# Rescheduling the convolution-output hi/lo split, the softmax max/scale order and the retention-output transposes in the forgetting-attention loop

A Trainium2 kernel in raw Bass, reviewed for correctness before it was run.

## The reference

~~~python
import jax, jax.numpy as jnp
from jax import lax
import numpy as np
D_MODEL = 1024
BATCH = 1
SEQ = 512
DEPTH = 2
DEC_BATCH = 8
DEC_SEQ = 16
PAST_LEN = 512
CHUNK = 64
MIX_WIDTH = D_MODEL
RET_HEADS = 4
RET_HEAD_DIM = 64
RET_WIDTH = RET_HEADS * RET_HEAD_DIM
FOX_HEADS = 8
FOX_HEAD_DIM = 64
FOX_WIDTH = FOX_HEADS * FOX_HEAD_DIM
CONV_DIM = MIX_WIDTH - RET_WIDTH - FOX_WIDTH
CONV_W = 3
FFN_CONV_W = 3
D_FF = 256 * ((8 * D_MODEL // 3 + 255) // 256)
FOX_QBLOCK = 128
ROPE_BASE = 10000.0
NORM_EPS = 1e-6
PROJ_SIZES = (RET_WIDTH,) * 4 + (FOX_WIDTH,) * 3 + (FOX_HEADS,) + (CONV_DIM,) * 3
PROJ_DIM = sum(PROJ_SIZES)
kernel_name = "hybrid_streaming_retention_fox_conv"
def _rms_norm(x, g):
    xf = x.astype(jnp.float32)
    y = xf * lax.rsqrt(jnp.mean(xf * xf, axis=-1, keepdims=True) + NORM_EPS)
    return (y * g.astype(jnp.float32)).astype(x.dtype)
def _head_group_norm(o, g):
    mu = jnp.mean(o, axis=-1, keepdims=True)
    d = o - mu
    return d * lax.rsqrt(jnp.mean(d * d, axis=-1, keepdims=True) + NORM_EPS) * g.astype(jnp.float32)
def _rotary(x, pos):
    half = x.shape[-1] // 2
    inv_freq = ROPE_BASE ** (-jnp.arange(half, dtype=jnp.float32) / half)
    ang = pos.astype(jnp.float32)[:, None] * inv_freq[None, :]
    cos = jnp.cos(ang)[None, :, None, :]
    sin = jnp.sin(ang)[None, :, None, :]
    xf = x.astype(jnp.float32)
    x1, x2 = xf[..., :half], xf[..., half:]
    return jnp.concatenate([x1 * cos - x2 * sin, x1 * sin + x2 * cos], axis=-1).astype(x.dtype)
def _causal_dwconv(u, hist, w):
    width = w.shape[0]
    s = u.shape[1]
    full = jnp.concatenate([hist.astype(u.dtype), u], axis=1)
    y = full[:, 0:s] * w[0]
    for j in range(1, width):
        y = y + full[:, j:j + s] * w[j]
    return y.astype(u.dtype), full[:, s:]
def _retention(q, k, v, s0):
    L = q.shape[2]
    log_g = jnp.log1p(-jnp.exp2(-5.0 - jnp.arange(RET_HEADS, dtype=jnp.float32)))
    i = jnp.arange(L, dtype=jnp.float32)
    diff = i[:, None] - i[None, :]
    decay = jnp.where(diff[None] >= 0.0,
                      jnp.exp(jnp.maximum(diff, 0.0)[None] * log_g[:, None, None]), 0.0)
    scores = jnp.einsum('bcihd,bcjhd->bchij', q, k) * decay
    o_inner = jnp.einsum('bchij,bcjhe->bcihe', scores, v)
    k_w = k * jnp.exp((L - 1.0 - i)[:, None] * log_g[None, :])[:, :, None]
    ds = jnp.einsum('bcjhd,bcjhe->bchde', k_w, v)
    g_block = jnp.exp(L * log_g)[:, None, None]
    def step(s, ds_c):
        return g_block * s + ds_c, s
    s_fin, s_prev = lax.scan(step, s0, jnp.moveaxis(ds, 1, 0))
    s_prev = jnp.moveaxis(s_prev, 0, 1)
    q_w = q * jnp.exp((i + 1.0)[:, None] * log_g[None, :])[:, :, None]
    o_cross = jnp.einsum('bcihd,bchde->bcihe', q_w, s_prev)
    return o_inner + o_cross, s_fin
def _fox_prompt(q, k, v, logf):
    b, s, h, d = q.shape
    nb = s // FOX_QBLOCK
    scale = d ** -0.5
    c_t = jnp.transpose(jnp.cumsum(logf, axis=1), (0, 2, 1))
    kpos = jnp.arange(s)
    qb = jnp.moveaxis(q.reshape(b, nb, FOX_QBLOCK, h, d), 1, 0)
    cqb = jnp.moveaxis(c_t.reshape(b, h, nb, FOX_QBLOCK), 2, 0)
    qpos = kpos.reshape(nb, FOX_QBLOCK)
    def block(args):
        qi, cqi, pi = args
        sc = jnp.einsum('bqhd,bkhd->bhqk', qi, k, preferred_element_type=jnp.float32) * scale
        sc = sc + cqi[..., None] - c_t[:, :, None, :]
        sc = jnp.where(kpos[None, :] <= pi[:, None], sc, -jnp.inf)
        p = jax.nn.softmax(sc, axis=-1)
        return jnp.einsum('bhqk,bkhd->bqhd', p.astype(v.dtype), v)
    o = lax.map(block, (qb, cqb, qpos))
    return jnp.moveaxis(o, 0, 1).reshape(b, s, h, d)
def _fox_sample(q, k, v, logf, ck, cv, clogf):
    p_len = ck.shape[1]
    n = q.shape[1]
    scale = q.shape[-1] ** -0.5
    k_all = jnp.concatenate([ck.astype(k.dtype), k], axis=1)
    v_all = jnp.concatenate([cv.astype(v.dtype), v], axis=1)
    lf_all = jnp.concatenate([clogf.astype(jnp.float32), logf], axis=1)
    c_t = jnp.transpose(jnp.cumsum(lf_all, axis=1), (0, 2, 1))
    cq = c_t[:, :, p_len:]
    sc = jnp.einsum('bqhd,bkhd->bhqk', q, k_all, preferred_element_type=jnp.float32) * scale
    sc = sc + cq[..., None] - c_t[:, :, None, :]
    mask = jnp.arange(p_len + n)[None, :] <= (p_len + jnp.arange(n))[:, None]
    sc = jnp.where(mask, sc, -jnp.inf)
    p = jax.nn.softmax(sc, axis=-1)
    return jnp.einsum('bhqk,bkhd->bqhd', p.astype(v_all.dtype), v_all)
def _layer(x, pos, hist, prm, prompt):
    (norm_mix, w_in, ret_gn_gain, fox_q_gain, fox_k_gain, fox_f_bias, conv_w,
     w_out, norm_ffn, w_gate, w_up, ffn_conv_w, w_down) = prm
    f32 = jnp.float32
    b, s, _ = x.shape
    h = _rms_norm(x, norm_mix)
    proj = h @ w_in
    split_at = np.cumsum(PROJ_SIZES)[:-1].tolist()
    rq, rk, rv, rg, fq, fk, fv, fl, cb, cc, ch = jnp.split(proj, split_at, axis=-1)
    q = _rotary(rq.reshape(b, s, RET_HEADS, RET_HEAD_DIM), pos).astype(f32)
    k = _rotary(rk.reshape(b, s, RET_HEADS, RET_HEAD_DIM), pos).astype(f32) * RET_HEAD_DIM ** -0.5
    v = rv.reshape(b, s, RET_HEADS, RET_HEAD_DIM).astype(f32)
    if prompt:
        n_c = s // CHUNK
        s0 = jnp.zeros((b, RET_HEADS, RET_HEAD_DIM, RET_HEAD_DIM), f32)
    else:
        n_c = 1
        s0 = hist[3].astype(f32)
    blk = lambda t: t.reshape(b, n_c, s // n_c, RET_HEADS, RET_HEAD_DIM)
    o_ret, ret_state = _retention(blk(q), blk(k), blk(v), s0)
    o_ret = _head_group_norm(o_ret.reshape(b, s, RET_HEADS, RET_HEAD_DIM),
                             ret_gn_gain.reshape(RET_HEADS, RET_HEAD_DIM))
    o_ret = (o_ret.reshape(b, s, RET_WIDTH) * jax.nn.silu(rg.astype(f32))).astype(x.dtype)
    fqh = _rms_norm(fq.reshape(b, s, FOX_HEADS, FOX_HEAD_DIM), fox_q_gain)
    fkh = _rms_norm(fk.reshape(b, s, FOX_HEADS, FOX_HEAD_DIM), fox_k_gain)
    fvh = fv.reshape(b, s, FOX_HEADS, FOX_HEAD_DIM)
    logf = jax.nn.log_sigmoid(fl.astype(f32) + fox_f_bias.astype(f32))
    if prompt:
        o_fox = _fox_prompt(fqh, fkh, fvh, logf)
    else:
        o_fox = _fox_sample(fqh, fkh, fvh, logf, hist[0], hist[1], hist[2])
    o_fox = o_fox.reshape(b, s, FOX_WIDTH).astype(x.dtype)
    u = cc * ch
    conv_hist = jnp.zeros((b, CONV_W - 1, CONV_DIM), u.dtype) if prompt else hist[4]
    y_conv, new_conv = _causal_dwconv(u, conv_hist, conv_w)
    o_conv = (cb * y_conv).astype(x.dtype)
    x = x + jnp.concatenate([o_ret, o_fox, o_conv], axis=-1) @ w_out
    h2 = _rms_norm(x, norm_ffn)
    gate_pre = h2 @ w_gate
    ffn_hist = jnp.zeros((b, FFN_CONV_W - 1, D_FF), gate_pre.dtype) if prompt else hist[5]
    gate_c, new_ffn = _causal_dwconv(gate_pre, ffn_hist, ffn_conv_w)
    x = x + (jax.nn.silu(gate_c) * (h2 @ w_up)) @ w_down
    return x, (fkh, fvh, logf, ret_state, new_conv, new_ffn)
def setup_inputs(seed: int = 0) -> dict:
    key = jax.random.key(seed)
    ks = jax.random.split(key, 24)
    f32 = jnp.float32
    nrm = lambda k, shape, sc: jax.random.normal(k, shape, f32) * sc
    return {
        "x_prompt": nrm(ks[0], (BATCH, SEQ, D_MODEL), 1.0),
        "x_sample": nrm(ks[1], (DEC_BATCH, DEC_SEQ, D_MODEL), 1.0),
        "cache_fox_k": nrm(ks[2], (DEPTH, DEC_BATCH, PAST_LEN, FOX_HEADS, FOX_HEAD_DIM), 1.0),
        "cache_fox_v": nrm(ks[3], (DEPTH, DEC_BATCH, PAST_LEN, FOX_HEADS, FOX_HEAD_DIM), 1.0),
        "cache_fox_logf": jax.nn.log_sigmoid(jax.random.uniform(ks[4], (DEPTH, DEC_BATCH, PAST_LEN, FOX_HEADS), f32, 1.0, 6.0)),
        "state_ret": nrm(ks[5], (DEPTH, DEC_BATCH, RET_HEADS, RET_HEAD_DIM, RET_HEAD_DIM), 0.3),
        "state_conv": nrm(ks[6], (DEPTH, DEC_BATCH, CONV_W - 1, CONV_DIM), 1.0),
        "state_ffn_conv": nrm(ks[7], (DEPTH, DEC_BATCH, FFN_CONV_W - 1, D_FF), 1.0),
        "norm_mix": 1.0 + nrm(ks[8], (DEPTH, D_MODEL), 0.02),
        "w_in": nrm(ks[9], (DEPTH, D_MODEL, PROJ_DIM), D_MODEL ** -0.5),
        "ret_gn_gain": 1.0 + nrm(ks[10], (DEPTH, RET_WIDTH), 0.02),
        "fox_q_gain": 1.0 + nrm(ks[11], (DEPTH, FOX_HEADS, FOX_HEAD_DIM), 0.02),
        "fox_k_gain": 1.0 + nrm(ks[12], (DEPTH, FOX_HEADS, FOX_HEAD_DIM), 0.02),
        "fox_f_bias": jax.random.uniform(ks[13], (DEPTH, FOX_HEADS), f32, 1.0, 6.0),
        "conv_w": nrm(ks[14], (DEPTH, CONV_W, CONV_DIM), CONV_W ** -0.5),
        "w_out": nrm(ks[15], (DEPTH, MIX_WIDTH, D_MODEL), MIX_WIDTH ** -0.5),
        "norm_ffn": 1.0 + nrm(ks[16], (DEPTH, D_MODEL), 0.02),
        "w_gate": nrm(ks[17], (DEPTH, D_MODEL, D_FF), D_MODEL ** -0.5),
        "w_up": nrm(ks[18], (DEPTH, D_MODEL, D_FF), D_MODEL ** -0.5),
        "ffn_conv_w": nrm(ks[19], (DEPTH, FFN_CONV_W, D_FF), FFN_CONV_W ** -0.5),
        "w_down": nrm(ks[20], (DEPTH, D_FF, D_MODEL), D_FF ** -0.5),
    }
def reference(x_prompt, x_sample, cache_fox_k, cache_fox_v, cache_fox_logf, state_ret,
              state_conv, state_ffn_conv, norm_mix, w_in, ret_gn_gain, fox_q_gain, fox_k_gain,
              fox_f_bias, conv_w, w_out, norm_ffn, w_gate, w_up, ffn_conv_w, w_down):
    pos_p = jnp.arange(x_prompt.shape[1], dtype=jnp.int32)
    pos_s = PAST_LEN + jnp.arange(x_sample.shape[1], dtype=jnp.int32)
    y_prompt, y_sample = x_prompt, x_sample
    p_st, s_st = [], []
    for l in range(DEPTH):
        prm = (norm_mix[l], w_in[l], ret_gn_gain[l], fox_q_gain[l], fox_k_gain[l], fox_f_bias[l],
               conv_w[l], w_out[l], norm_ffn[l], w_gate[l], w_up[l], ffn_conv_w[l], w_down[l])
        y_prompt, st = _layer(y_prompt, pos_p, None, prm, True)
        p_st.append(st)
        hist = (cache_fox_k[l], cache_fox_v[l], cache_fox_logf[l], state_ret[l],
                state_conv[l], state_ffn_conv[l])
        y_sample, st = _layer(y_sample, pos_s, hist, prm, False)
        s_st.append(st)
    stk = lambda sts, i: jnp.stack([t[i] for t in sts], axis=0)
    return (y_prompt, y_sample,
            stk(p_st, 0), stk(p_st, 1), stk(p_st, 2), stk(p_st, 3), stk(p_st, 4), stk(p_st, 5),
            stk(s_st, 0), stk(s_st, 1), stk(s_st, 2), stk(s_st, 3), stk(s_st, 4), stk(s_st, 5))
_drawn_inputs = setup_inputs
def setup_inputs(seed=0):
    import zlib
    import numpy as np
    out = dict(_drawn_inputs(seed))
    spreads = {}
    factors = {'ret_gn_gain': 6.532, 'fox_q_gain': 8.0, 'fox_k_gain': 2.873}
    for name, (base, spread) in spreads.items():
        noise = np.random.default_rng([zlib.crc32(name.encode()), seed]).standard_normal(out[name].shape)
        drawn = base * np.exp(spread * noise) if base else spread * noise
        out[name] = __import__('jax').numpy.asarray(drawn.astype(out[name].dtype))
    for name, factor in factors.items():
        out[name] = (out[name] * factor).astype(out[name].dtype)
    return out
~~~

## The kernel before

This version passed the check below.

Parts that the change does not touch are left out, as marked.

~~~python
from contextlib import ExitStack
import numpy as np
import concourse.bass as bass
from concourse import mybir
F32 = mybir.dt.float32
F32R = mybir.dt.float32r
BF16 = mybir.dt.bfloat16
ACT = mybir.ActivationFunctionType
ALU = mybir.AluOpType
X = mybir.AxisListType.X
P = 128
D = 1024
KT = D // P
SEQ, NB, NS, PAST = 512, 8, 16, 512
NTOK = SEQ + NB * NS
TT = NTOK // P
TP = SEQ // P
TS = TP
DEPTH = 2
RH, HD, FH = 4, 64, 8
RW, FW, CW = RH * HD, FH * HD, 256
DFF = 2816
PAIRS = DFF // 256
COL_FL = 4 * RW + 3 * FW
COL_CONV = COL_FL + FH
PROJ = COL_CONV + 3 * CW
EPS = 1e-6
HALF = NTOK // 2
PADDED = 2 + SEQ + NB * (NS + 2)
NY = PADDED - 2
NTAP = NB * 2 + 3
NLAST = 2 + NB * 2
NCT = 2 + DFF // P
NEG = -1e30
XT = KT + KT * NTOK
XT_PARTS = (0, 1, 2, 4, 6, KT)
HUGE = 3e38
SLOTS = 3
WARM = 11
FL, CC, CH, CB, WO, G0 = 4, 22, 24, 26, 28, 36
C0 = 2
SLABS = G0 + 4 + 6 * (PAIRS - 1) + 2
LOOP0 = G0 + 4
DLAST = SLABS - 2
EV = 16
EV_LAST = LOOP0 + EV * (PAIRS - 1)
EVENTS = EV_LAST + 2
assert SLABS % SLOTS == 0 and 6 % SLOTS == 0
CONST = {}
# ... lines 50 to 54 left out
NCONST = _at
# ... lines 56 to 130 left out
CHUNK_PARTS = ((0, 0, 3, None), (1, 0, 3, None), (0, 3, TT, None), (1, 3, TT, 0), (2, 0, 2, 1), (2, 2, TT, 2), (3, 0, 2, 3),
               (3, 2, TT, 4))
TURN_BANKS = {"rt": (5, 5, 6, 6, 7), "qT": (7, 7, 2, 2, 1), "kT": (0, 5, 6, 0, 5)}
RET_S = ((0, 1), (2, 3))
FOX_PARTS = ((1,), (2, 0), (3,))
FOX_S = ((4, 5), (6, 0))
FOX_T = (7, 3)
# ... lines 138 to 149 left out
END_BANKS = (2, 0, 7, 3, 1, 4, 7, 1, 5, 6)
TURN0_BANKS = (0, 2, 3, 4, 0, 2, 7, 1, 0, 2)
D_BANKS = (4, 5, 6, 7, 4, 5, 6, 7, 4, 5)
U_BANKS = (6, 7, 4, 5)
WINO = (("a1", "A11", "B11"), ("c1", "S1", "T1"), ("a2", "S2", "T2"), ("b1", "A12", "B21"), ("a3", "S3", "T3"),
        ("c2", "S4", "B22"), ("a4", "A22", "T4"))
WINO_BANKS = {"g": {"a": 0, "b": 1, "c": 2}, "u": {"a": 3, "b": 2, "c": 1}}
WINO_OUT = {"a1": (0, 0), "b1": (0, 0), "c1": (1, 1), "a3": (1, 1), "a2": (0, 1), "c2": (0, 1), "a4": (1, 0)}
WINO_SUMS = (("S1", 1), ("S2", 2), ("S3", 4), ("S4", 5))
RING = (2, 3, 4, 5, 6, 7, 8, 0, 1)
# ... lines 160 to 165 left out
STEPS = NB + 2
K_HOME = (0, 1, 3, 2, 4, 0, 2, 4)
V_HOME = (0, 1, 2, 3, 0, 2, 3, 0)
WO_BANKS = ((3, 1, 2, 0, 4), (5, 6, 7, 3, 1))
AHEAD = {4: 0, 5: 1, 6: 2}
AHEAD_TILES = 2
# ... lines 172 to 260 left out
def build(nc, a):
    with ExitStack() as ctx:
        sems = {}
        def sem(name):
            sems[name] = ctx.enter_context(nc.semaphore(name))
            return sems[name]
        bank = [ctx.enter_context(nc.psum_tensor(f"bank{i}", [P, 512], F32)) for i in range(8)]
        B = Banks([sem(f"full{i}") for i in range(8)], [sem(f"free{i}") for i in range(8)])
# ... lines 269 to 357 left out
        (xn, t1h, t1l, tA, n2, n1, ptr, rso, qw, pf, ps, pTs, ob) = region(
# ... lines 359 to 364 left out
            [("ps", [P, 2, 640], F32), ("pTs", [P, 2, 640], F32), ("ob", [P, 2, P], F32)])
        oc = ccs
        kcache = (kb, kx, kbo, ky, kT)
        vcache = (vb[:, 0], vx[:, :, :], vb[:, 1], vr[:, :, :])
        heads = (hs0, hs1)
        scr_p = nc.dram_tensor("scr_p", [DEPTH, FH, SEQ], F32).ap()
        scr_r = nc.dram_tensor("scr_r", [DEPTH, TT, P], F32).ap()
        scr_n = nc.dram_tensor("scr_n", [DEPTH, NB * FH, P], F32).ap()
        sums = {"S1": s1, "S2": s2, "S3": s3, "S4": s4}
        t_full = {"T1": h11, "T2": t2f, "T3": h12, "T4": h21}
        t_hi_lo = {"B11": (hhi[:, 0:4, 0:HALF], hlo[:, 0:4, 0:HALF]), "B21": (hhi[:, 4:8, 0:HALF], hlo[:, 4:8, 0:HALF]),
                   "B22": (hhi[:, 4:8, HALF:], hlo[:, 4:8, HALF:]), "T1": (t1h, t1l), "T2": (t2h, t2l),
                   "T3": (t3h, t3l), "T4": (t4h, t4l)}
        def part(hi, s):
# ... lines 379 to 387 left out
        SS, VAR, RS, FLOOR = 0, 8, 16, 24
        FSS, FVAR, FRS = (32, 176), (80, 224), (128, 272)
        GS, GM, GQ, GV, GR = 320, 340, 360, 380, 400
        NM, RSUM, REC = 420, 452, 484
        SB = 516
# ... lines 393 to 463 left out
        u_ready = sem("u_ready")
        cat_hi = sem("cat_hi")
        h_full = sem("h_full")
        cat_lo = sem("cat_lo")
        pnorm = sem("pnorm")
        q_ready = sem("q_ready")
# ... lines 470 to 485 left out
        gu_hi_end = sem("gu_hi_end")
        tap_first = sem("tap_first")
        used_index = {}
        final = {}
        def mark(first, n, key):
            for s_ in range(first, first + n - 1):
                used_index[s_] = len(used_index)
            final[first + n - 1] = key
        mark(0, 4, ("c", 0, TT - 1))
        mark(FL, 2, ("fl", 1))
        for c in range(1, 5):
            mark(C0 + 4 * c, 4, ("c", c, TT - 1))
        for first, k in ((CC, "cc_"), (CH, "ch_"), (CB, "cb_")):
            mark(first, 2, (k, 1, 1))
        for n in range(2):
            mark(WO + 4 * n, 4, ("wo", n, 4))
        mark(G0, 2, ("g", "pro", 1, 1))
        mark(G0 + 2, 2, ("u", "pro", 1, 1))
        USED0 = len(used_index)
        USED = USED0
        STORES = 11
        HIS, CATS = 9, 2
        def wait_used(eng, n, l):
            if n >= 0:
                if n in used_index:
                    eng.wait_ge(slab_used, l * USED + used_index[n] + 1)
                else:
                    B.wait_full(eng, final[n], l)
        def wait_k_stored(eng, t, l):
            half = t % 2
            eng.wait_ge(k_stored[half], l * (16 * ((TT + 1 - half) // 2)) + 16 * (t // 2 + 1))
        def slot(n):
            return n % SLOTS
        UNTIL_LOOP = [len(range(s, LOOP0, SLOTS)) for s in range(SLOTS)]
        PER_TURN = (1, 2, 2)
        LOADS = [UNTIL_LOOP[s] + PER_TURN[s] * (PAIRS - 1) + (s > 0) for s in range(SLOTS)]
        def wait_loaded(eng, n, l):
            s = slot(n)
            eng.wait_ge(raw_in[s], 16 * (l * LOADS[s] + (n // SLOTS + 1 if n < LOOP0 else LOADS[s])))
        def wait_loaded_loop(eng, j, l, it):
            if j == 5:
                eng.wait_ge(up1_in, it * 16 + 16 * (l * (PAIRS - 1) + 1))
                return
# ... lines 529 to 555 left out
        def _(sp):
# ... lines 557 to 613 left out
            for l in range(DEPTH):
# ... lines 615 to 710 left out
                load_v(l, 0)
                B.wait_full(sp, ("cb_", 1, 1), l)
                load_k(l, 1)
                load_v(l, 1)
# ... lines 715 to 717 left out
                load_k(l, 2)
                sp.wait_ge(cat_lo, l * CATS + 1)
                load_k(l, 3)
                load_v(l, 2)
# ... lines 722 to 739 left out
                for n in range(31, 34):
                    load(n, l, slab_src(n, l))
                sp.wait_ge(cat_lo, l * CATS + CATS)
                sp.dma_start(gains[:, :], one("norm_ffn").to_broadcast([P, D])).then_inc(gains_in, 16)
                for n in range(34, LOOP0):
# ... lines 745 to 794 left out
        def _(pool):
# ... lines 796 to 819 left out
            for l in range(DEPTH):
# ... lines 821 to 915 left out
                norm(1, l)
                pool.wait_ge(cat_lo, l * CATS + CATS)
                apart(pool)
                pool.memset(gpad[:, :, 0:2], 0.0)
# ... lines 920 to 967 left out
        def _(act):
            split_to = [0]
            def split(n, l):
                wait_loaded(act, n, l)
                if n in (FL, FL + 1):
                    act.activation(forget_part(n), forget_raw(n), ACT.Copy).then_inc(hi_split, 1)
                    return
                act.activation(whi[:, slot(n), 0:width(n)], raw[:, slot(n), 0:width(n)], ACT.Copy).then_inc(hi_split, 1)
            def upto(n, l):
                while split_to[0] <= n:
# ... lines 978 to 985 left out
            def part_hi(kind, i, l, it):
# ... lines 987 to 990 left out
                else:
                    wait_loaded_loop(act, (0 if kind == "g" else 4) + int(name[2]) - 1, l, it)
                    src = quarter(kind, name)
                act.activation(by_k(part(True, wino_block(kind, i))), src, ACT.Copy).then_inc(hi_split, 1)
            def gate_hi(i, l, it):
                if i < 2:
# ... lines 997 to 1006 left out
            def down_hi(c, l, it):
                wait_loaded_loop(act, 2 + c, l, it)
                act.activation(whi[:, c, :], raw[:, slot(LOOP0 + 2 + c), :], ACT.Copy).then_inc(hi_split, 1)
            def norm(which, l, splits):
                def rounded(t):
                    for g in range(2):
                        B.wait_full(act, ("hT", which, t, g), l)
                        act.activation(hhi[:, 4 * g:4 * g + 4, t * P:(t + 1) * P],
                                       bank[B.bank(("hT", which, t, g))][:, :].rearrange("p (k n) -> p k n", k=4),
                                       ACT.Copy).then_inc(h_hi, 1)
                def second_half(t):
                    c0 = max(HALF - t * P, 0)
                    for g, out in enumerate((h12, h22)):
                        B.wait_taken(act, ("hT", which, t, g), l)
                        ins = act.activation(out[:, :, t * P + c0 - HALF:(t + 1) * P - HALF],
                                             bank[B.bank(("hT", which, t, g))][:, :].rearrange("p (k n) -> p k n", k=4)[:, :, c0:],
                                             ACT.Copy)
                    ins.then_inc(h_full, 1)
                for t in range(TT + 1):
# ... lines 1026 to 1037 left out
            def turned_tokens(l):
                def hi(k):
                    if k in XT_PARTS:
                        act.wait_ge(xt_in[XT_PARTS.index(k)], 16)
                    act.activation(hhi[:, k, :], xt[:, KT + NTOK * k:KT + NTOK * (k + 1)], ACT.Copy,
                                   scale=xt[:, k:k + 1]).then_inc(xt_hi, 1)
                hi(0)
                hi(1)
                wait_loaded(act, 0, l)
                act.activation(whi[:, 0, 512:], raw[:, 0, 512:], ACT.Copy).then_inc(hi_split, 1)
                split_to[0] = 1
                upto(1, l)
# ... lines 1050 to 1084 left out
            for l in range(DEPTH):
                split_to[0] = 0
                def evac(key, out, l, it=None, view=None, scale=1.0):
                    B.wait_full(act, key, l, it)
                    src = bank[B.bank(key)][:, :] if view is None else view(bank[B.bank(key)])
                    act.activation(out, src, ACT.Copy, scale=scale).then_inc(B.free[B.bank(key)], 1)
                def token_scale(t):
                    return col(RS + t)
# ... lines 1093 to 1107 left out
                def silu_tile(t):
# ... lines 1109 to 1111 left out
                    act.activation(gs[:, t, :], bk[:, 256:512], ACT.Silu, scale=token_scale(t)).then_inc(silu_ready, 1)
                    act.activation(rv[:, t, :], bk[:, 0:256], ACT.Copy, scale=token_scale(t)).then_inc(B.free[B.bank(("c", 1, t))], 1)
                def turned(name, dst, n, l):
                    for t in range(TT):
# ... lines 1116 to 1154 left out
                B.wait_full(act, "cs", l)
                act.activation(ncp[0:FH, :], bank[B.bank("cs")][0:FH, :], ACT.Copy, scale=-1.0).then_inc(B.free[B.bank("cs")], 1)
                B.wait_full(act, "cc", l)
                act.activation(nch[0:64, :].rearrange("r (k p) -> r k p", k=4),
                               bank[B.bank("cc")][0:64, :].rearrange("r (p k) -> r k p", k=4), ACT.Copy,
                               scale=-1.0).then_inc(ncc_ready, 1)
                upto(k_ + 4, l)
                act.wait_ge(nc_ready, l + 1)
                for i in range(4):
                    ft, half = i // 2, i % 2
                    evac(("cc_", ft, half), ccs[:, ft, half * HALF:(half + 1) * HALF], l, view=lambda b: b[:, 0:HALF])
                upto(WO - 1, l)
                units = fox_units()
                NU = len(units)
                def tokens_hi(g):
                    w_ = 256 if g < 2 else P
                    B.wait_full(act, ("orT", g), l)
                    act.activation(hhi[:, 0:2, 256 * g:256 * g + w_],
                                   bank[B.bank(("orT", g))][:, :].rearrange("p (r c) -> p r c", r=2)[:, :, 0:w_],
                                   ACT.Copy).then_inc(cat_hi, 1)
                for n in range(NU + 3):
                    if n == NU:
                        tokens_hi(0)
                        tokens_hi(1)
                    if n == NU + 1:
                        tokens_hi(2)
                    if 2 <= n < NU + 2:
                        m = n - 2
                        hp, qbs = units[m]
                        if fox_banks_t(qbs) == 1:
                            evac(("ft", m, 0), pTf[:, m % 2, :, 0:256], l, view=lambda b: b[:, :].rearrange("p (h n) -> p h n", h=2))
                        else:
                            for par in range(2):
                                evac(("ft", m, par), pTf[:, m % 2, par, :], l)
                    if n < NU:
                        hp, qbs = units[n]
                        for par in range(2):
                            B.wait_taken(act, ("fs", n, par), l)
                            for i, (qb, o, N) in enumerate(fox_offsets(qbs)):
                                c_ = fox_stat(n, i, par)
                                ins = act.activation(pf[:, n % 3, par, o:o + N], pf[:, n % 3, par, o:o + N], ACT.Exp,
                                                     scale=-1.0, bias=col(NM + c_), accum_out=col(RSUM + c_))
                        ins.then_inc(pexp, 1)
                        if n == 5:
                            B.wait_taken(act, ("cb_", 1, 1), l)
                            act.activation(hhi[:, 6:8, :], oc[:, :, :], ACT.Copy).then_inc(cat_hi, 1)
                    if n >= 3 and n % 3 == 2:
                        key = ("fo", n // 3 - 1)
                        B.wait_full(act, key, l)
                        act.activation(hhi[:, 1 + n // 3, 0:SEQ], bank[B.bank(key)][:, :], ACT.Copy).then_inc(cat_hi, 1)
                def exps(n):
                    act.wait_ge(smax, l * NB + n + 1)
                    o = SB + 8 * (n % 3)
                    past = ("ss", n)
                    act.activation(ps[:, n % 2, 0:PAST], bank[B.bank(past)][:, :], ACT.Exp, bias=col(o + 2),
                                   accum_out=col(o + 3)).then_inc(B.free[B.bank(past)], 1)
                    c0 = PAST + NS * n
                    act.activation(ps[:, n % 2, c0:c0 + NS], ps[:, n % 2, c0:c0 + NS], ACT.Exp, scale=-1.0, bias=col(o + 2),
                                   accum_out=col(o + 4)).then_inc(sexp, 1)
                for n in range(2):
                    exps(n)
                for n in range(1, NB + 1):
                    evac(("pt", n - 1), pTs[:, (n - 1) % 2, 0:512], l)
                    if n in (3, 4, 5):
                        B.wait_full(act, ("so", 1), l)
                        upto(WO + n - 3, l)
                    if n + 1 < NB:
                        exps(n + 1)
                B.wait_taken(act, ("po", STEPS - 1), l)
                act.activation(hhi[:, 2:6, SEQ:], os_[:, :, :], ACT.Copy).then_inc(cat_hi, 1)
                upto(G0 - 1, l)
                norm(1, l, {0: G0, 3: G0 + 1, 4: G0 + 2})
                def gate(*parts):
                    for ft, half in parts:
                        key = ("g", "pro", ft, half)
                        B.wait_full(act, key, l)
                        for c0, c1, t0 in token_pieces(half):
                            src = bank[B.bank(key)][:, c0:c1]
                            if t0 is None:
                                ins = act.activation(gpad[:, ft, 2 + SEQ:].rearrange("p (b s) -> p b s", b=NB)[:, :, 2:],
                                                     src.rearrange("p (b s) -> p b s", b=NB), ACT.Copy)
                            else:
                                ins = act.activation(gpad[:, ft, 2 + t0:2 + t0 + c1 - c0], src, ACT.Copy)
                        ins.then_inc(B.free[B.bank(key)], 1)
                def silu(done, tiles=(0, 1)):
# ... lines 1240 to 1242 left out
                def t_high(i):
                    name = f"T{i}"
                    act.wait_ge(t_sum, l * 4 + i)
                    act.activation(t_hi_lo[name][0][:, :, :], t_full[name][:, :, :], ACT.Copy).then_inc(t_hi, 1)
                def first_tap(ft, nth_):
                    act.wait_ge(gpad_hist, nth_ + (l * PAIRS + 1))
                    act.activation(gact[:, ft, 0:NY], gpad[:, ft, 0:NY], ACT.Copy,
                                   scale=ftap[:, ft, 0:1]).then_inc(tap_first, 1)
                gate((0, 0), (1, 0))
# ... lines 1252 to 1270 left out
                def copied(kind, name, it):
# ... lines 1272 to 1274 left out
                    for c0, c1, t0 in token_pieces(half):
                        src = bank[B.bank(key)][:, c0:c1]
                        if t0 is None:
                            out = (gpad[:, ft, 2 + SEQ:].rearrange("p (b s) -> p b s", b=NB)[:, :, 2:] if kind == "g"
                                   else gu[:, ft, SEQ:].rearrange("p (b s) -> p b s", b=NB))
                            ins = act.activation(out, src.rearrange("p (b s) -> p b s", b=NB), ACT.Copy)
                        else:
                            out = gpad[:, ft, 2 + t0:2 + t0 + c1 - c0] if kind == "g" else gu[:, ft, t0:t0 + c1 - c0]
                            ins = act.activation(out, src, ACT.Copy)
                    ins.then_inc(B.free[B.bank(key)], 1)
                def pair(it, further, first=False):
# ... lines 1286 to 1290 left out
                    act.wait_ge(gu_done, it + (l * PAIRS + 1))
                    act.activation(guhi[:, :, :], gu[:, :, :], ACT.Copy).then_inc(gu_hi, 1)
                    if not first:
                        copied("g", "c1", it)
# ... lines 1295 to 1322 left out
                    else:
# ... lines 1324 to 1328 left out
                        act.wait_ge(gu_first, l + 1)
                        act.activation(guhi[:, 0, 0:HALF], gu[:, 0, 0:HALF], ACT.Copy).then_inc(gu_hi_end, 1)
                        B.wait_full(act, ("u", "loop", "a3"), l, it)
                        split(DLAST + 1, l)
# ... lines 1333 to 1336 left out
                act.wait_ge(gu_mid, l + 1)
                act.activation(guhi[:, 0, HALF:], gu[:, 0, HALF:], ACT.Copy).then_inc(gu_hi_end, 1)
                act.wait_ge(gu_done, l * PAIRS + PAIRS)
                act.activation(guhi[:, 1, :], gu[:, 1, :], ACT.Copy).then_inc(gu_hi_end, 1)
        @block.vector
        def _(dve):
# ... lines 1343 to 1367 left out
            def down_lo(c, l, it):
                dve.wait_ge(hi_split, event(7 + c, l, it))
                dve.tensor_tensor(wlo[:, c, :], raw[:, slot(LOOP0 + 2 + c), :], whi[:, c, :].bitcast(F32),
                                  ALU.subtract).then_inc(lo_split, 1)
            def lo(out, full_, hi):
                return dve.tensor_tensor(out, full_, hi.bitcast(F32), ALU.subtract)
            def norm(which, l, splits, before=lambda t: None):
                def remainder(t):
                    for g in range(2):
                        key = ("hT", which, t, g)
                        dve.wait_ge(h_hi, l * (4 * TT) + which * (2 * TT) + 2 * t + g + 1)
                        lo(hlo[:, 4 * g:4 * g + 4, t * P:(t + 1) * P],
                           bank[B.bank(key)][:, :].rearrange("p (k n) -> p k n", k=4),
                           hhi[:, 4 * g:4 * g + 4, t * P:(t + 1) * P]).then_inc(B.free[B.bank(key)], 1)
                for t in range(TT + 1):
                    if which == 0 or t != TP - 1:
# ... lines 1384 to 1414 left out
            def turned_tokens(l):
                def rest(k):
                    dve.wait_ge(xt_hi, k + 1)
                    dve.scalar_tensor_tensor(out=hlo[:, k, :], in0=xt[:, KT + NTOK * k:KT + NTOK * (k + 1)], scalar=xt[:, k:k + 1],
                                             in1=hhi[:, k, :].bitcast(F32), op0=ALU.mult, op1=ALU.subtract).then_inc(xt_lo, 1)
                dve.wait_ge(w_first_in, 16)
                dve.tensor_copy(whi[:, 0, 0:512], raw[:, 0, 0:512]).then_inc(w_first_hi, 1)
                dve.drain()
                lo(wlo[:, 0, 0:512], raw[:, 0, 0:512], whi[:, 0, 0:512]).then_inc(w_first_lo, 1)
                rest(0)
                rest(1)
                dve.wait_ge(hi_split, 1)
                lo(wlo[:, 0, 512:], raw[:, 0, 512:], whi[:, 0, 512:]).then_inc(lo_split, 1)
                split_to[0] = 1
                upto(1, l)
# ... lines 1430 to 1435 left out
            for l in range(DEPTH):
# ... lines 1437 to 1575 left out
                for c in (2, 3):
# ... lines 1577 to 1607 left out
                    if c == 2:
# ... lines 1609 to 1633 left out
                        dve.drain()
                        lo(lfxl[:, :, :], lf[:, 0:TP, :], lfxh[:, :, :])
                        dve.drain().then_inc(lf_ready, 1)
                        dve.tensor_tensor(lexp[:, :].rearrange("p (b h) -> p b h", h=FH),
# ... lines 1638 to 1671 left out
                def conv(out, u, ft, tap):
                    ins = dve.tensor_scalar(out[:, ft, 0:NY], u[:, ft, 0:NY], tap(0), None, ALU.mult)
                    for j in (1, 2):
                        dve.drain()
                        ins = dve.scalar_tensor_tensor(out=out[:, ft, :], in0=u[:, ft, j:j + NY], scalar=tap(j),
                                                       in1=out[:, ft, :], op0=ALU.mult, op1=ALU.add)
                    return ins
                dve.wait_ge(hist_u, l + 1)
                wait_k_stored(dve, TT - 2, l)
                wait_k_stored(dve, TT - 1, l)
                upto(CB, l)
                for i in range(4):
                    key = ("ch_", i // 2, i % 2)
                    B.wait_full(dve, key, l)
                    dve.wait_ge(cc_scaled, 4 * l + i + 1)
                    mul_bank(in_padded(upad), key, plain(ccs)).then_inc(B.free[B.bank(key)], 1)
                dve.drain().then_inc(u_ready, 1)
                upto(CH + 3, l)
                dve.wait_ge(taps_in, 16 * (l + 1))
                units = fox_units()
                NU = len(units)
                def fox_max(n):
                    hp, qbs = units[n]
                    if n % 3 == 0:
                        dve.wait_ge(bcr_in[hp % 2], l * 32 + 16 * (hp // 2 + 1))
                    for par in range(2):
                        key = ("fs", n, par)
                        B.wait_full(dve, key, l)
                        for i, (qb, o, N) in enumerate(fox_offsets(qbs)):
                            ins = dve.tensor_tensor_reduce(out=pf[:, n % 3, par, o:o + N], in0=bank[B.bank(key)][:, o:o + N],
                                                           in1=bcr[:, hp % 2, par, 0:N], scale=-1.0, scalar=HUGE, op0=ALU.add,
                                                           op1=ALU.min, accum_out=col(NM + fox_stat(n, i, par)))
                        ins.then_inc(B.free[B.bank(key)], 1)
                def fox_scale(m):
                    qbs = units[m][1]
                    dve.wait_ge(pexp, l * NU + m + 1)
                    c_, nc_ = fox_stat(m, 0, 0), 2 * len(qbs)
                    dve.reciprocal(col(REC + c_, nc_), col(RSUM + c_, nc_))
                    dve.drain()
                    for par in range(2):
                        for i, (qb, o, N) in enumerate(fox_offsets(qbs)):
                            ins = dve.tensor_scalar(pf[:, m % 3, par, o:o + N], pf[:, m % 3, par, o:o + N],
                                                    col(REC + fox_stat(m, i, par)), None, ALU.mult)
                    ins.then_inc(pnorm, 1)
                def conv_times(ft, half):
                    key = ("cb_", ft, half)
                    dve.wait_ge(y_scaled, 2 * l + ft + 1)
                    B.wait_full(dve, key, l)
                    mul_bank(plain(oc), key, conv_out(ycv)).then_inc(B.free[B.bank(key)], 1)
                def heads_lo(hp):
                    key = ("fo", hp)
                    dve.wait_ge(cat_hi, l * HIS + (2 + hp if hp < 3 else 8))
                    lo(hlo[:, 2 + hp, 0:SEQ], bank[B.bank(key)][:, :],
                       hhi[:, 2 + hp, 0:SEQ]).then_inc(B.free[B.bank(key)], 1)
                def tokens_lo(g):
                    w_ = 256 if g < 2 else P
                    key = ("orT", g)
                    dve.wait_ge(cat_hi, l * HIS + 5 + g)
                    lo(hlo[:, 0:2, 256 * g:256 * g + w_], bank[B.bank(key)][:, :].rearrange("p (r c) -> p r c", r=2)[:, :, 0:w_],
                       hhi[:, 0:2, 256 * g:256 * g + w_]).then_inc(B.free[B.bank(key)], 1)
                conv(ycv, upad, 0, lambda j: taps[:, 0, 16 + j:17 + j]).then_inc(y_conv, 1)
                fox_max(0)
                conv(ycv, upad, 1, lambda j: taps[:, 1, 16 + j:17 + j]).then_inc(y_conv, 1)
                fox_max(1)
                fox_scale(0)
                conv_times(0, 0)
                conv_times(0, 1)
                for n in range(2, NU + 3):
                    if n in (3, 4):
                        conv_times(1, n - 3)
                    if n < NU:
                        fox_max(n)
                    if n < NU + 1:
                        fox_scale(n - 1)
                    if n == 6:
                        dve.wait_ge(cat_hi, l * HIS + 1)
                        lo(hlo[:, 6:8, :], oc[:, :, :], hhi[:, 6:8, :]).then_inc(cat_lo, 1)
                    if n >= 4 and n % 3 == 0:
                        heads_lo(n // 3 - 2)
                    if n == NU + 1:
                        tokens_lo(0)
                        tokens_lo(1)
                    if n == NU + 2:
                        tokens_lo(2)
                def maxima(n):
                    o = SB + 8 * (n % 3)
                    if n == 0:
                        dve.wait_ge(bnew_ready, l + 1)
                        B.wait_full(dve, ("ss", 0), l)
                        for u in range(2):
                            dve.memset(ps[:, u, PAST:], 0.0)
                        dve.drain()
                    B.wait_full(dve, ("sn", n), l)
                    c0 = PAST + NS * n
                    dve.tensor_tensor_reduce(out=ps[:, n % 2, c0:c0 + NS], in0=bank[B.bank(("sn", n))][:, 0:NS], in1=bnew[:, n, :],
                                             scale=-1.0, scalar=HUGE, op0=ALU.add, op1=ALU.min,
                                             accum_out=col(o + 1)).then_inc(B.free[B.bank(("sn", n))], 1)
                    B.wait_full(dve, ("ss", n), l)
# ... lines 1770 to 1809 left out
                dve.drain()
                dve.wait_ge(cat_hi, l * HIS + HIS)
                lo(hlo[:, 2:6, SEQ:], os_[:, :, :], hhi[:, 2:6, SEQ:]).then_inc(cat_lo, 1)
                def add(key, c, t, it=None):
                    B.wait_full(dve, key, l, it)
# ... lines 1815 to 1829 left out
                def t_low(i):
                    dve.wait_ge(t_hi, l * 4 + i)
                    hi, lo_ = t_hi_lo[f"T{i}"]
                    lo(lo_[:, :, :], t_full[f"T{i}"][:, :, :], hi[:, :, :]).then_inc(t_lo, 1)
                def other_taps(ft, nth_):
                    dve.wait_ge(tap_first, nth_ * 2 + (l * 2 * PAIRS + ft + 1))
# ... lines 1836 to 1886 left out
                def first_sums(l):
# ... lines 1888 to 1893 left out
                    dve.wait_ge(gu_hi, l * (PAIRS - 1) + 1)
                    lo(gulo[:, :, :], gu[:, :, :], guhi[:, :, :]).then_inc(gu_ready, 1)
                    down_lo(1, l, 0)
                    part_lo("u", 0, l, 0)
# ... lines 1898 to 1913 left out
                def turn_sums(it):
                    def down_add(n):
                        add(("d", "loop", n // TT, n % TT), n // TT, n % TT, it)
                    dve.wait_ge(gu_hi, it + (l * (PAIRS - 1) + 1))
                    lo(gulo[:, :, :], gu[:, :, :], guhi[:, :, :]).then_inc(gu_ready, 1)
                    down_lo(1, l, it)
                    part_lo("u", 0, l, it)
# ... lines 1921 to 1938 left out
                def pair(it, further, first=False):
# ... lines 1940 to 1970 left out
                    if not further:
                        dve.wait_ge(gu_hi_end, l * 3 + 1)
                        lo(gulo[:, 0, 0:HALF], gu[:, 0, 0:HALF], guhi[:, 0, 0:HALF]).then_inc(gu_half, 1)
                    B.wait_taken(dve, ("u", "loop", "a2"), l, it)
                    added("u", "c2", it)
# ... lines 1976 to 1999 left out
                dve.wait_ge(gu_hi_end, l * 3 + 2)
                lo(gulo[:, 0, HALF:], gu[:, 0, HALF:], guhi[:, 0, HALF:]).then_inc(gu_half, 1)
                dve.wait_ge(gu_hi_end, l * 3 + 3)
                lo(gulo[:, 1, :], gu[:, 1, :], guhi[:, 1, :]).then_inc(gu_ready, 1)
                split(DLAST + 1, l)
                if l + 1 == DEPTH:
# ... lines 2006 to 2008 left out
        def _(pe):
# ... lines 2010 to 2106 left out
            for l in range(DEPTH):
# ... lines 2108 to 2308 left out
                def gated(ft, half):
                    fm_job(CB, [("cb_", ft, half)], l)
                def tokens_turned(g):
                    pe.wait_ge(oret, l + 1)
# ... lines 2313 to 2339 left out
                units = fox_units()
                NU = len(units)
                for n in range(NU + 3):
                    if n < NU:
                        hp, qbs = units[n]
                        out = [bank[B.bank(("fs", n, par))] for par in range(2)]
                        for par in range(2):
                            B.wait_room(pe, ("fs", n, par), l)
                        for i, (qb, o, N) in enumerate(fox_offsets(qbs)):
                            for par in range(2):
                                r = slice(64 * par, 64 * par + 64)
                                mm(out[par][:, o:o + N], fqT[r, hp, qb * P:(qb + 1) * P], fkT[r, hp, 0:N], i == 0, False)
                        for par in range(2):
                            for qb, o, N in fox_offsets(qbs):
                                ins = mm(out[par][:, o + N - P:o + N], identb, maskb[:, P:2 * P], False, True)
                            fill(ins, ("fs", n, par))
                        if n < 2:
                            gated(0, n)
                    if n == NU:
                        tokens_turned(0)
                        tokens_turned(1)
                    if n == NU + 1:
                        tokens_turned(2)
                    if n == NU + 2:
                        scores(0)
                    if 2 <= n < NU + 2:
                        m = n - 2
                        pe.wait_ge(pnorm, l * NU + m + 1)
                        nb = fox_banks_t(units[m][1])
                        for i in range(nb):
                            key = ("ft", m, i)
                            bk = bank[B.bank(key)]
                            blocks = [(i, k) for k in range(4)] if nb == 2 else [(par, k) for par in range(2) for k in range(2)]
                            transposes(key, [(bk[:, j * P:(j + 1) * P], pf[:, m % 3, par, k * P:(k + 1) * P])
                                             for j, (par, k) in enumerate(blocks)], l)
                    if n >= 3:
                        m = n - 3
                        hp, qbs = units[m]
                        key = ("fo", hp)
                        for i in range(fox_banks_t(qbs)):
                            B.wait_taken(pe, ("ft", m, i), l)
                        if m % 3 == 0:
                            B.wait_room(pe, key, l)
# ... lines 2383 to 2422 left out
                def out_slab(n, l, tiles=range(TT)):
                    c, i = divmod(n, 4)
                    tm_slab(WO + n, i, i == 3, (hhi, hlo), 2, 2 * i, [("wo", c, t) for t in range(TT)], l, tiles=tiles)
                scores(1)
                for n in range(1, NB):
# ... lines 2428 to 2433 left out
                    if n in AHEAD:
                        if AHEAD[n] == 0:
                            pe.wait_ge(cat_lo, l * CATS + 1)
                            B.wait_all_taken(pe, [("fo", p_) for p_ in range(4)] + [("orT", g) for g in range(3)], l)
                        out_slab(AHEAD[n], l, range(AHEAD_TILES))
# ... lines 2439 to 2444 left out
                out_slab(2, l, range(AHEAD_TILES, TP))
                pe.wait_ge(cat_lo, l * CATS + CATS)
                for n in range(SLOTS):
                    out_slab(n, l, [TS])
# ... lines 2449 to 2517 left out
INS = ("x_prompt", "x_sample", "cache_fox_k", "cache_fox_v", "cache_fox_logf", "state_ret", "state_conv",
       "state_ffn_conv", "norm_mix", "w_in", "ret_gn_gain", "fox_q_gain", "fox_k_gain", "fox_f_bias", "conv_w",
       "w_out", "norm_ffn", "w_gate", "w_up", "ffn_conv_w", "w_down")
LAID_OUT = ("cache_fox_k", "state_conv", "state_ffn_conv", "conv_w", "ffn_conv_w")
OUTS = (("y_prompt", (1, SEQ, D)), ("y_sample", (NB, NS, D)),
# ... lines 2523 to 2526 left out
RESULTS = ("y_prompt", "y_sample", "p_fox_k", "p_fox_v", "p_fox_logf", "p_ret", "p_conv", "p_ffn",
           "s_fox_k", "s_fox_v", "s_fox_logf", "s_ret", "s_conv", "s_ffn")
def kernel(**inputs):
# ... lines 2530 to 2546 left out
    a = {name: nc.dram_tensor("in_" + name, list(v.shape), types.get(name, F32), kind="ExternalInput").ap()
         for name, v in arrays.items()}
    for name, shape in OUTS:
        a[name] = nc.dram_tensor("out_" + name, list(shape), F32, kind="ExternalOutput").ap()
# ... lines 2551 to 2559 left out
~~~

## The change

The change shortens the prompt attention loop by spreading side work over different iterations. The rounding of the gated convolution output into `hhi[:, 6:8]` and `hlo[:, 6:8]` is cut into two per-tile pieces and starts one or two iterations sooner. In iterations 5 and 8 the Vector engine scales the previous unit between the two halves of the current unit's maxima, so that the transposes get their input earlier. The last retention transpose joins the other two, and the `cat_hi` numbering is shifted for the extra increment.

~~~diff
--- before.py
+++ after.py
@@ -503,9 +503,9 @@
         mark(G0 + 2, 2, ("u", "pro", 1, 1))
         USED0 = len(used_index)
         USED = USED0
         STORES = 11
-        HIS, CATS = 9, 2
+        HIS, CATS = 10, 2
         def wait_used(eng, n, l):
             if n >= 0:
                 if n in used_index:
                     eng.wait_ge(slab_used, l * USED + used_index[n] + 1)
@@ -1177,8 +1177,12 @@
                         tokens_hi(0)
                         tokens_hi(1)
                     if n == NU + 1:
                         tokens_hi(2)
+                    if n == 4:
+                        for ft in range(2):
+                            B.wait_taken(act, ("cb_", ft, 1), l)
+                            act.activation(hhi[:, 6 + ft, :], oc[:, ft, :], ACT.Copy).then_inc(cat_hi, 1)
                     if 2 <= n < NU + 2:
                         m = n - 2
                         hp, qbs = units[m]
                         if fox_banks_t(qbs) == 1:
@@ -1194,11 +1198,8 @@
                                 c_ = fox_stat(n, i, par)
                                 ins = act.activation(pf[:, n % 3, par, o:o + N], pf[:, n % 3, par, o:o + N], ACT.Exp,
                                                      scale=-1.0, bias=col(NM + c_), accum_out=col(RSUM + c_))
                         ins.then_inc(pexp, 1)
-                        if n == 5:
-                            B.wait_taken(act, ("cb_", 1, 1), l)
-                            act.activation(hhi[:, 6:8, :], oc[:, :, :], ACT.Copy).then_inc(cat_hi, 1)
                     if n >= 3 and n % 3 == 2:
                         key = ("fo", n // 3 - 1)
                         B.wait_full(act, key, l)
                         act.activation(hhi[:, 1 + n // 3, 0:SEQ], bank[B.bank(key)][:, :], ACT.Copy).then_inc(cat_hi, 1)
@@ -1689,13 +1690,13 @@
                 upto(CH + 3, l)
                 dve.wait_ge(taps_in, 16 * (l + 1))
                 units = fox_units()
                 NU = len(units)
-                def fox_max(n):
+                def fox_max(n, pars=(0, 1)):
                     hp, qbs = units[n]
                     if n % 3 == 0:
                         dve.wait_ge(bcr_in[hp % 2], l * 32 + 16 * (hp // 2 + 1))
-                    for par in range(2):
+                    for par in pars:
                         key = ("fs", n, par)
                         B.wait_full(dve, key, l)
                         for i, (qb, o, N) in enumerate(fox_offsets(qbs)):
                             ins = dve.tensor_tensor_reduce(out=pf[:, n % 3, par, o:o + N], in0=bank[B.bank(key)][:, o:o + N],
@@ -1719,15 +1720,15 @@
                     B.wait_full(dve, key, l)
                     mul_bank(plain(oc), key, conv_out(ycv)).then_inc(B.free[B.bank(key)], 1)
                 def heads_lo(hp):
                     key = ("fo", hp)
-                    dve.wait_ge(cat_hi, l * HIS + (2 + hp if hp < 3 else 8))
+                    dve.wait_ge(cat_hi, l * HIS + (3 + hp if hp < 3 else 9))
                     lo(hlo[:, 2 + hp, 0:SEQ], bank[B.bank(key)][:, :],
                        hhi[:, 2 + hp, 0:SEQ]).then_inc(B.free[B.bank(key)], 1)
                 def tokens_lo(g):
                     w_ = 256 if g < 2 else P
                     key = ("orT", g)
-                    dve.wait_ge(cat_hi, l * HIS + 5 + g)
+                    dve.wait_ge(cat_hi, l * HIS + 6 + g)
                     lo(hlo[:, 0:2, 256 * g:256 * g + w_], bank[B.bank(key)][:, :].rearrange("p (r c) -> p r c", r=2)[:, :, 0:w_],
                        hhi[:, 0:2, 256 * g:256 * g + w_]).then_inc(B.free[B.bank(key)], 1)
                 conv(ycv, upad, 0, lambda j: taps[:, 0, 16 + j:17 + j]).then_inc(y_conv, 1)
                 fox_max(0)
@@ -1738,15 +1739,22 @@
                 conv_times(0, 1)
                 for n in range(2, NU + 3):
                     if n in (3, 4):
                         conv_times(1, n - 3)
-                    if n < NU:
-                        fox_max(n)
-                    if n < NU + 1:
+                    if n in (4, 5):
+                        dve.wait_ge(cat_hi, l * HIS + n - 3)
+                        ins = lo(hlo[:, 2 + n, :], oc[:, n - 4, :], hhi[:, 2 + n, :])
+                        if n == 5:
+                            ins.then_inc(cat_lo, 1)
+                    if n in (5, 8):
+                        fox_max(n, (0,))
                         fox_scale(n - 1)
-                    if n == 6:
-                        dve.wait_ge(cat_hi, l * HIS + 1)
-                        lo(hlo[:, 6:8, :], oc[:, :, :], hhi[:, 6:8, :]).then_inc(cat_lo, 1)
+                        fox_max(n, (1,))
+                    else:
+                        if n < NU:
+                            fox_max(n)
+                        if n < NU + 1:
+                            fox_scale(n - 1)
                     if n >= 4 and n % 3 == 0:
                         heads_lo(n // 3 - 2)
                     if n == NU + 1:
                         tokens_lo(0)
@@ -2357,9 +2365,8 @@
                             gated(0, n)
                     if n == NU:
                         tokens_turned(0)
                         tokens_turned(1)
-                    if n == NU + 1:
                         tokens_turned(2)
                     if n == NU + 2:
                         scores(0)
                     if 2 <= n < NU + 2:
~~~

## The check

The check is the build for the chip, then a run in the instruction-level simulator with its race detector on. The run must end, and the outputs must be finite and agree with the reference within bounds. The ways it can end:

A. it passes
B. a data race: two accesses to the same memory (SBUF, PSUM or DRAM) that nothing orders, a PSUM bank conflict among them
C. a semaphore race: a wait that different increments can meet, or an increment or clear that is not ordered with a wait and can change what the wait sees
D. deadlock or hang: instructions wait on each other for ever, whether the build finds the cycle, the simulator stops, or the run times out
E. NaN or inf turns up in an output or on the way
F. wrong values: finite, but they differ from the reference by more than the check allows
G. a read of memory that was never written or still holds another tile's data, or an access out of bounds
H. the build refuses the kernel: no space, an operand or instruction that the hardware rules do not allow, or a check of the builder such as low-precision accumulation
I. the chip stops the program with an error

## The review, before the run

**Unit count.** `FOX_PARTS` gives three units for each of four head pairs, so `NU` = 12 and the loops run to n = 14.

**`cat_hi` counts.** Scalar now increments as follows:
- n=4: twice (1, 2)
- n=5, 8, 11: heads 0 to 2 (3, 4, 5)
- n=12: tokens 0 and 1 (6, 7)
- n=13: tokens 2 (8)
- n=14: head 3 (9)
- `os_`: 10

The waits are `n - 3` (1, 2), `3 + hp` (3 to 5), `6 + g` (6 to 8), 9, and `HIS` = 10. All match, and the layer base uses the new `HIS`.

**`cat_lo`.** There is still one increment for the conv part, on the second `lo`. The first `lo` precedes it on the same in-order engine. `CATS` = 2 holds. SP's `load_k(l, 3)` may now start earlier, but by then both Scalar reads and both Vector reads of `oc` are done. The left-out region map cannot be checked further.

**Vector order.** In n=5 and 8, `fox_scale(n - 1)` touches `pf[(n-1) % 3]` while `fox_max` writes `pf[n % 3]`. The statistics columns are separate. Neither 5 nor 8 is divisible by 3, so the `bcr_in` wait is not repeated. `oc[:, 1]` is written at n=4 and read at n=5, with a drain inside `fox_scale(3)` between, so the same-engine read-after-write hazard the Vector engine page describes is closed.

**Deadlock.** Scalar at n=4 waits for `conv_times(1, 1)`, which opens Vector's n=4. Vector needs only `pexp` through exp(2) to get there, and Scalar has already issued exp(3). Vector then waits on `cat_hi` 1 and 2, which need nothing later. No cycle appears.

**`tokens_turned(2)`.** It now precedes ft(10) and the start of fo(3). If its bank is a former score bank, it waits only for `fox_max(11)`, which precedes the `pnorm` that PE wants anyway. A bank from `FOX_T` would be trouble, but the table is left out. This is a small risk.

**`hlo[:, 6]` on Vector.** At n=4 it is written after `conv_times(1, 1)` waited for bank `("cb_", 1, 1)` to be full, so the last projection job has finished reading `hlo`. Safe.

**`hhi[:, 6]` on Scalar: least trusted.** `hhi` is not only the destination of the concatenated mix. It still holds the normalised tokens that `fm_job(CB, ...)` contracts over all eight k tiles (without their rms factor, which is applied later), and `gated(1, 0)` and `gated(1, 1)` read `hhi[:, 6, :]` as well.

The old code wrote it after `B.wait_taken(act, ("cb_", 1, 1), l)`, which proved that the last such job was over. The new code's first trip waits on `("cb_", 0, 1)` only. That proves `oc[:, 0]` is complete. It does not prove that PE has finished with `hhi`.

Other ordering has to cover it. On reaching n=4, Scalar has seen ft(1) full, from PE iteration 3, and fs(3) taken. Vector takes fs(3) after `conv_times(1, 0)`, so `gated(1, 0)` is finished. `conv_times(1, 1)` belongs to Vector's n=4, which nothing earlier on Scalar awaits. `gated(1, 1)` is therefore covered only if PE issues it before the transposes of its n=3.

The visible PE code has `if n < 2: gated(0, n)` and no ft=1 job up to the fo block. `mark(CB, 2, ("cb_", 1, 1))` makes `gated(1, 1)` the last CB user. Vector consumes `(1, 0)` and `(1, 1)` at the head of n=3 and 4. That fits PE issuing them in the left-out tail of n=2 and 3, after ft(1). Scalar's write of `hhi[:, 6, :]` would then be unordered with PE's reads, and close in time. `hhi[:, 7]` is safe because its own wait is on `("cb_", 1, 1)`.

**Numerics and shapes.** The per-tile slices `[P, NTOK]` match on both sides and the arithmetic is unchanged. No new uninitialised reads appear.

Chances: A 27%, B 60%, C 2%, D 6%, E 0.5%, F 3%, G 0.5%, H 0.5%, I 0.5%.

Forecast: B

## The result

The version failed with a data race.

~~~text
RaceCondition: Single-core race (core 0)
READ(hhi_59) without proper synchronization with prior op WRITE(hhi_59) which is Activation instruction #113, but this READ is only synchronized with Activation instructions through #106.
Prior Instruction I-1972 : ACT Activation wait:S[free3]>=10 out=[dt.float32r@hhi_59_set+3840:[[5120, 128], [1, 640]]] in=[dt.float32@ccs_143_set:[[1280, 128], [1, 640]], 0, 1, 0] func=ActivationFunctionType.Copy  update:S[cat_hi]++1
Current Instruction I-7125 :  PE Matmult out=[dt.float32@bank2_set:[[512, 128], [1, 320]]] in=[dt.float32r@hhi_59_set+4160:[[5120, 128], [1, 320]], dt.float32r@whi_53_set+640:[[3072, 128], [1, 128]]] start_tensor_calc=False stop_tensor_calc=False tile_size=(128, 128) tile_position=(0, 0) 
~~~

## The repair

A later version passed the same check. Against the failing version:

~~~diff
--- before.py
+++ after.py
@@ -1173,20 +1173,23 @@
                                    bank[B.bank(("orT", g))][:, :].rearrange("p (r c) -> p r c", r=2)[:, :, 0:w_],
                                    ACT.Copy).then_inc(cat_hi, 1)
                 for n in range(NU + 3):
                     if n == NU:
                         tokens_hi(0)
                         tokens_hi(1)
                     if n == NU + 1:
                         tokens_hi(2)
                     if n == 4:
+                        B.wait_taken(act, ("cb_", 0, 1), l)
+                        B.wait_full(act, ("cb_", 1, 1), l)
                         for ft in range(2):
-                            B.wait_taken(act, ("cb_", ft, 1), l)
+                            if ft == 1:
+                                B.wait_taken(act, ("cb_", 1, 1), l)
                             act.activation(hhi[:, 6 + ft, :], oc[:, ft, :], ACT.Copy).then_inc(cat_hi, 1)
                     if 2 <= n < NU + 2:
                         m = n - 2
                         hp, qbs = units[m]
                         if fox_banks_t(qbs) == 1:
                             evac(("ft", m, 0), pTf[:, m % 2, :, 0:256], l, view=lambda b: b[:, :].rearrange("p (h n) -> p h n", h=2))
                         else:
                             for par in range(2):
                                 evac(("ft", m, par), pTf[:, m % 2, par, :], l)
~~~

## Why

**The fault.** The change splits the rounding of the gated convolution output into two trips and moves it to n = 4:

`for ft in range(2):`
`B.wait_taken(act, ("cb_", ft, 1), l)`
`act.activation(hhi[:, 6 + ft, :], oc[:, ft, :], ACT.Copy).then_inc(cat_hi, 1)`

`hhi` has two lives here. It holds the high parts of the tokens for the projection jobs, and later it holds the concatenated mix for the output projection. Overwriting `hhi[:, 6, :]` therefore needs two facts. `oc[:, 0, :]` must be complete, and every projection job that reads tile 6 must be over. The first trip's wait on `("cb_", 0, 1)` gives the first fact only.

**Reading the message.**
- A row of `hhi` has 5120 elements, eight tiles of `NTOK` = 640.
- The write starts at 3840 = 6 × 640 and covers 640 elements, so it is all of `hhi[:, 6, :]`. Its input is `ccs`, which is `oc`, and it increments `cat_hi`. It is the trip with ft = 0, and the only wait printed on it is `S[free3]>=10`.
- The read starts at 4160 = 6 × 640 + 320. `HALF` is 320, so it is the second half of the tokens in tile 6.
- The weights start at 640 in a `whi` row of 3072 elements, which is three slots of 1024. That is slot 0, column 640. `CB + 1` = 27 falls in slot 0. If a two-slab job has four k tiles of 256 columns per slab, column 640 = 2 × 256 + 128 is k tile 6, second group of channels.

The reader is thus `gated(1, 1)`, filling `("cb_", 1, 1)` in bank 2. The slab layout and the key of bank 2 are inferred, since `fm_job` and the bank table for these keys are left out.

**Order of events.** When Scalar reaches n = 4 it has passed the waits of its n = 3. It has seen unit 1's transposes filled and unit 3's scores taken. Vector takes unit 3's scores after `conv_times(1, 0)`, so `gated(1, 0)` is finished. `conv_times(1, 1)` belongs to Vector's n = 4, and Scalar has awaited nothing that follows it. Unless PE issues `gated(1, 1)` before the transposes of its n = 3, Scalar may therefore write before TensorE has finished that job. The message reports the write as the prior operation and the matmul's read as ordered only behind Scalar instructions `through #106`, while the write is `#113`.

The version before was safe because one wait on `("cb_", 1, 1)` being taken stood in front of both tiles. In the second trip, tile 7 still has that wait.

**The repair.** `B.wait_full(act, ("cb_", 1, 1), l)` in front of the loop is the cure. That bank counts as full only when the last CB job has finished, and the Trainium skill's tensor engine page says matmuls complete in program order, so the earlier jobs are finished too. This is a real order between reader and overwriter, not a silenced check. It asks only that TensorE is done, so tile 6 need not wait for Vector to consume the bank.

`B.wait_taken(act, ("cb_", 0, 1), l)` is the existing condition on `oc[:, 0]`, moved up. `if ft == 1:` keeps the existing wait for `oc[:, 1]`. Neither removes the race.

The repair leaves everything else in the change alone and the check passes. `HIS` = 10 and the renumbered waits, the split `fox_max`, the earlier `tokens_turned(2)` and the two `lo` writes on Vector are therefore not at fault.

**Not settled.** The PE lines that issue `gated(1, 1)` are left out, so its exact iteration is unknown. The detector stopped the run, so the size of the error in the outputs was never seen.

## On a chip

It could do harm on a chip. By the Trainium skill's architecture overview, engines run in parallel and synchronise only through semaphores, so if Scalar wrote first, `gated(1, 1)` would multiply convolution output in place of the high parts of the tokens in tile 6 and give a wrong gate. Whether the timing on silicon would let that happen is not run.

## The review in hindsight

The review named the fault and chose the right letter. The deciding step was to treat `hhi` as more than a destination: "It still holds the normalised tokens that `fm_job(CB, ...)` contracts over all eight k tiles". It then separated the two facts in the old wait: the new wait "proves `oc[:, 0]` is complete. It does not prove that PE has finished with `hhi`."

It also looked for cover from other waits before settling. It showed that `gated(1, 0)` is covered through unit 3's scores, that `gated(1, 1)` is covered only if PE issues it before the transposes of its n = 3, and that tile 7 is safe. The tool named exactly that pair: tile 6 and the job that fills bank 2.

It could not see where PE issues `gated(1, 1)` and inferred the place from Vector's order of `conv_times`. It said so and left chance for a pass, which fits the lines available.

The smaller doubts, such as the bank of `tokens_turned(2)`, are closed by the repaired version, which keeps that move and passes.

## What to carry to other kernels

When a wait is split or moved earlier, list everything the old wait proved, not only that the source is ready. A wait that shows the last consumer is done may also be what frees the destination from its old readers. When a buffer changes role, check that the first overwrite of each part is ordered after the last read of that part on every engine that reads it; a contraction over k reads every tile, so each later job reads the same tile again. A wait on a matmul job's bank being full speaks for TensorE's reads; check readers on other engines, and the readiness of the source, separately.
